# Transformer layers: stick-breaking, differential and softmax attention, experts, gated feed-forward

A Trainium2 kernel in Tile, and a series of changes to it. Each change is traced through the code, then its result is given.

The kernel keeps activations transposed, as eight tiles of 128 features by 512 tokens, and computes its dense products from high and low float32r parts with three matmuls each, in `mm3`. TensorE accumulates in eight PSUM banks that `ps` hands out in least-recently-used order within a ring, while ScalarE and VectorE evacuate, normalise and split the results, GpSimd takes some elementwise work, and weights stream in by DMA. In `mixer1` the function `weave` interleaves the code of three generators, which are stick-breaking attention, differential attention and the next projections. SBUF tiles come from tagged pools with fixed slot counts, and `Pool.tile` lets a pool's own count override the count written at the call. The framework derives the semaphores from each tile's reads and writes, and a tile keeps its slot from its first write to its last access.

## The inputs

The reference program's inputs, by name, type and shape:

~~~text
x: float32 [1, 512, 1024]
p: float32 [2, 1, 512, 256]
positions: int32 [1, 512]
g_mix: float32 [2, 1024]
w_in: float32 [2, 1024, 5120]
lam_q1: float32 [2, 64]
lam_k1: float32 [2, 64]
lam_q2: float32 [2, 64]
lam_k2: float32 [2, 64]
g_subln: float32 [2, 128]
w_br_a: float32 [2, 512, 1024]
w_br_b: float32 [2, 512, 1024]
w_o: float32 [2, 1024, 1024]
g_ffn: float32 [2, 1024]
w_router_group: float32 [2, 1024, 4]
b_router_group: float32 [2, 4]
w_router_expert: float32 [2, 1024, 32]
b_router_expert: float32 [2, 32]
w_exp_gate: float32 [2, 32, 1024, 256]
w_exp_up: float32 [2, 32, 1024, 256]
w_exp_down: float32 [2, 32, 256, 1024]
g_ple: float32 [2, 1024]
w_ple: float32 [2, 256, 1024]
w_ple_gate: float32 [2, 1024, 1024]
g_final: float32 [1024]
positions_2: int32 [1, 512]
ffn1_pre_g_2: float32 [1, 1024]
ffn1_post_g_2: float32 [1, 1024]
ffn1_w_gate_2: float32 [1, 1024, 2816]
ffn1_w_up_2: float32 [1, 1024, 2816]
ffn1_w_down_2: float32 [1, 2816, 1024]
mix_pre_g_2: float32 [1, 1024]
w_in_2: float32 [1, 1024, 4256]
b_gate_2: float32 [1, 2048]
q_norm_g_2: float32 [1, 384]
w_uq_2: float32 [1, 384, 768]
kv_norm_g_2: float32 [1, 256]
w_uk_2: float32 [1, 256, 512]
w_uv_2: float32 [1, 256, 512]
w_branch_a_2: float32 [1, 512, 1024]
w_branch_b_2: float32 [1, 512, 1024]
w_out_2: float32 [1, 1024, 1024]
mix_post_g_2: float32 [1, 1024]
ffn2_pre_g_2: float32 [1, 1024]
ffn2_post_g_2: float32 [1, 1024]
ffn2_w_gate_2: float32 [1, 1024, 2816]
ffn2_w_up_2: float32 [1, 1024, 2816]
ffn2_w_down_2: float32 [1, 2816, 1024]
~~~

## The kernel

This version passes the check below. Parts that the changes do not touch are left out, as marked.

~~~python
import math
from contextlib import ExitStack
from itertools import chain
import ml_dtypes
import numpy as np
import concourse.bass as bass
from concourse import mybir
F = mybir.dt.float32
R = mybir.dt.float32r
BF = mybir.dt.bfloat16
I32 = mybir.dt.int32
U32 = mybir.dt.uint32
AF = mybir.ActivationFunctionType
ALU = mybir.AluOpType
AX = mybir.AxisListType
S = 512
NT = 4
D = 1024
KT = 8
DEPTH = 2
EPS = 1e-6
NE = 32
CAP = 64
ROUNDS = S // CAP
NRAW, NMORE = 3, 2
NSPLIT, MSPLIT = 2, 3
NEGBIG = -1e30
BF16 = ml_dtypes.bfloat16
def _inv(theta, half):
    return (1.0 / (np.float32(theta) ** (np.arange(half, dtype=np.float32) / np.float32(half)))).astype(np.float32)
INV1 = (np.float32(500000.0) ** (-np.arange(0, 16, 2, dtype=np.float32) / np.float32(16))).astype(np.float32)
INV2 = _inv(500000.0, 8)
INVM = _inv(10000.0, 16)
def _cols(v):
    return np.ascontiguousarray(v.reshape(-1, 128).T)
def _stat(w, kt):
    m = w.shape[1] // 128
    return w.reshape(kt, 128, m, 128).transpose(2, 1, 0, 3).reshape(m, 128, kt * 128)
def _mov(w, kt):
    n = w.shape[1]
    return w.reshape(kt, 128, n).transpose(1, 0, 2).reshape(128, kt * n)
def _pair(a, b):
    return np.concatenate([a, b], axis=-1)
# ... lines 44 to 60 left out
def layouts(i):
# ... lines 62 to 68 left out
    def col(name, v):
        c = _cols(v)
        at[name] = (sum(x.shape[1] for x in vec), c.shape[1])
        vec.append(c)
# ... lines 73 to 134 left out
    return o, at
def weave(*parts):
    live = [[g, n, 0] for g, n in parts]
    while live:
        w = min(live, key=lambda w: (w[2] + 0.5) / w[1])
        w[2] += 1
        if next(w[0], live) is live:
            live.remove(w)
class Pool:
    def __init__(self, pool, bufs):
        self.pool, self.bufs = pool, bufs
    def tile(self, shape, dt, tag, name, bufs=1):
        return self.pool.tile(shape, dt, tag=tag, name=name, bufs=self.bufs.get(tag, bufs))
class Ahead:
    def __init__(self, b, gain=None, back=None, keep=None):
        self.b, self.gain, self.back, self.keep = b, gain, back, keep
        self.xs, self.xg, self.t = [], [], 0
    def tile(self, x, square=True, quick=False):
        b, nc, t = self.b, self.b.nc, self.t
        if self.gain is not None:
            g = b.g(self.gain)[:, t:t + 1]
            hi, lo = b.pair()
            if self.keep is None:
                if quick:
                    nc.vector.tensor_scalar(hi, x, g, None, op0=ALU.mult)
                else:
                    nc.scalar.activation(hi, x, AF.Copy, scale=g)
                nc.vector.scalar_tensor_tensor(lo, x, g, hi.bitcast(F), op0=ALU.mult, op1=ALU.subtract)
            else:
                f = self.keep.tile([128, S], F, tag="xg", name=b.name("xg"), bufs=KT)
                nc.vector.tensor_scalar(f, x, g, None, op0=ALU.mult)
                b.parts(f, hi, lo)
                self.xg.append(f)
            self.xs.append((hi, lo))
        if self.back is not None:
            nc.sync.dma_start(self.back[:, t], x)
        self.t += 1
        if square:
            self.square(t, x)
    def square(self, t, x):
        b, nc = self.b, self.b.nc
        if t == 0:
            self.sum = b.kp.tile([128, S], F, tag="ssq", name=b.name("ssq"), bufs=1)
            nc.scalar.activation(self.sum, x, AF.Square)
        else:
            sq = b.kp.tile([128, S], F, tag="ta", name=b.name("sq"), bufs=2)
            nc.scalar.activation(sq, x, AF.Square)
            if t == KT - 1:
                self.sums = [self.sum, sq]
            else:
                nc.vector.tensor_add(self.sum, self.sum, sq)
    def rstd(self):
        return self.b.rstd(self.sums, D)
class Store:
    def __init__(self, b, out):
        self.b, self.out, self.t = b, out, 0
    def square(self, t, x):
        pass
    def tile(self, x, square=True, quick=False):
        self.b.nc.sync.dma_start(self.out[:, self.t], x)
        self.t += 1
class Build:
    def __init__(self, tc, I, at, taps=None):
        self.tc, self.nc, self.I, self.at, self.taps = tc, tc.nc, I, at, taps
        self.ctx = ExitStack()
        self.uid = 0
        self.cp = self.ctx.enter_context(tc.tile_pool(name="const", bufs=1))
        self.pp = self.ctx.enter_context(tc.tile_pool(name="psum", bufs=1, space=bass.MemoryType.PSUM))
        self.used = [0] * 8
        self.banks(acc=2, s=3, t=3)
        self.dp = self.ctx.enter_context(tc.tile_pool(name="dram", bufs=1, space=bass.MemoryType.DRAM))
        self.xp = self.ctx.enter_context(tc.tile_pool(name="acts", bufs=1))
        self.wp = self.ctx.enter_context(tc.tile_pool(name="weights", bufs=1))
        self.kp = self.ctx.enter_context(tc.tile_pool(name="work", bufs=1))
        self.more, self.turn, self.sturn = None, 0, 0
        self.wide = False
        self.first, self.pieces = None, {}
        self.set_users, self.set_load = [], None
    def name(self, s):
        self.uid += 1
        return f"{s}_{self.uid}"
    def table(self, which):
        ins = self.nc.scalar.preload_act_table_set(which)
        for i in self.set_users:
            self.order(ins, i)
        if self.set_load is not None and not self.set_users:
            self.order(ins, self.set_load)
        self.set_users, self.set_load = [], ins
    def order(self, later, earlier):
        self.tc.add_manual_dep(later.ins, earlier.ins.name,
                               mybir.DependencyInfo(mybir.DependencyClass.NoSync, mybir.DependencyReason.DATA),
                               reason="table sets")
    def act(self, out, in_, func, **kw):
        ins = self.nc.scalar.activation(out, in_, func, **kw)
        self.order(ins, self.set_load)
        self.set_users.append(ins)
        return ins
    def tap(self, name, ap):
        if self.taps and name in self.taps:
            self.nc.sync.dma_start(self.taps[name], ap)
    def pool(self, ctx, name, side="left", **bufs):
        return Pool(ctx.enter_context(self.tc.tile_pool(name=self.name(name), bufs=1, side=side, reuse_waits="tile")), bufs)
    def xtile(self, name="x"):
        return self.xp.tile([128, S], F, tag="x", name=self.name(name), bufs=KT)
    def pair(self, name="xs"):
        return (self.xp.tile([128, S], R, tag="xh", name=self.name(name + "h"), bufs=KT),
                self.xp.tile([128, S], R, tag="xl", name=self.name(name + "l"), bufs=KT))
    def banks(self, **n):
        banks = iter(range(8))
        self.rings = {tag: [next(banks) for _ in range(k)] for tag, k in n.items()}
        self.rings["wide"] = self.rings["acc"] + self.rings["s"]
    def acc(self):
        return self.ps("wide" if self.wide else "acc")
    def ps(self, tag):
        bank = min(self.rings[tag], key=lambda i: self.used[i])
        self.used[bank] = max(self.used) + 1
        return self.pp.tile([128, 512], F, tag=f"bank{bank}", name=self.name(tag), bufs=1)
    def load(self, ap, ring=None):
        if self.first is not None:
            t, self.first = self.first, None
            return t
        if ring is None and self.more is not None:
            self.turn = (self.turn + 1) % (NRAW + NMORE)
        if ring == "more" or (ring is None and self.more is not None and self.turn >= NRAW):
            t = self.more.tile([128, 2048], F, tag="more", name=self.name("more"), bufs=NMORE)
        else:
            t = self.wp.tile([128, 2048], F, tag="raw", name=self.name("raw"), bufs=NRAW)
        n = ap.shape[-1]
        self.nc.sync.dma_start(t[:, :n], ap)
        return t
    def split(self, raw, c0, n, lo_eng=None):
# ... lines 266 to 270 left out
        hi = pool.tile([128, 1024], R, tag="whi", name=self.name("whi"), bufs=bufs)
        lo = pool.tile([128, 1024], R, tag="wlo", name=self.name("wlo"), bufs=bufs)
# ... lines 273 to 275 left out
        return hi, lo
    def parts(self, src, hi, lo, hi_eng=None, lo_eng=None):
        if (hi_eng or self.nc.scalar) is self.nc.scalar:
            self.nc.scalar.copy(hi, src)
        else:
            hi_eng.tensor_copy(hi, src)
        (lo_eng or self.nc.vector).tensor_sub(lo, src, hi.bitcast(F))
    def mm3(self, out, wh, wl, xh, xl, first, last):
        mm = self.nc.tensor.matmul
        mm(out, wh, xh, start=first, stop=False)
        mm(out, wh, xl, start=False, stop=False)
        mm(out, wl, xh, start=False, stop=last)
    def constants(self):
        nc, cp = self.nc, self.cp
        T = lambda shape, dt, name: cp.tile(shape, dt, name=name)
        def ld(name, dt=F, once=False):
            ap = self.I[name]
            t = T(list(ap.shape), dt, "in_" + name) if not once else self.kp.tile([128, 512], F, tag="ta", name=name, bufs=2)
            t = t[:, :ap.shape[1]]
            (nc.scalar if name == "vec" else nc.sync).dma_start(t, ap)
            return t
# ... lines 297 to 312 left out
    def lambdas(self):
        nc = self.nc
        lam = self.kp.tile([128, 512], F, tag="ta", name="lam", bufs=2)
        nc.sync.dma_start(lam, self.I["lam"])
        for l in range(DEPTH):
            lv = lam[:, l * 256:(l + 1) * 256].rearrange("p (a b d) -> p a b d", a=2, b=2)
            pr = lv[:, 0]
            nc.vector.tensor_mul(pr, pr, lv[:, 1])
            sm = self.cp.tile([128, 2], F, name=f"lamsm{l}")
            nc.vector.tensor_reduce(sm, pr, axis=AX.X, op=ALU.add)
            self.act(sm, sm, AF.Exp)
            lm = self.cp.tile([128, 2], F, name=f"lam{l}")
            init = 0.8 - 0.6 * math.exp(-0.3 * l)
            nc.vector.tensor_sub(lm[:, 0:1], sm[:, 0:1], sm[:, 1:2])
            nc.vector.tensor_scalar(lm[:, 1:2], lm[:, 0:1], init, -1.0, op0=ALU.add, op1=ALU.mult)
            self.lam.append(lm[:, 1:2])
    def angles(self, name, pos, inv, sign, rows, tile):
        nc = self.nc
        ang, ps = tile(F), tile(I32)
        nc.sync.dma_start(ps, self.I[pos])
        nc.vector.tensor_copy(ang, ps)
        col = lambda c: self.cst[:, c:c + 1]
        nc.vector.tensor_scalar(ang, ang, col(inv), None, op0=ALU.mult)
        co, si = tile(F), ps.bitcast(F)
        self.trig(ang, co, si, tile(F), tile(F))
        nc.vector.tensor_scalar(si, si, col(sign), None, op0=ALU.mult)
        if rows is not None:
            nc.vector.tensor_scalar(co, co, col(rows), col(rows + 1), op0=ALU.mult, op1=ALU.add)
        d = self.dp.tile([128, 2, S], F, name=self.name("angles"))
        nc.sync.dma_start(d[:, 0], co)
        nc.sync.dma_start(d[:, 1], si)
        self.tabs[name] = d
    def table_of(self, name, pool):
        t = pool.tile([128, 2, S], F, tag="tab" + name, name=self.name("tab"))
        self.nc.sync.dma_start(t, self.tabs[name])
        return t[:, 0], t[:, 1]
    def trig(self, ang, co, si, k, r):
# ... lines 350 to 361 left out
        nc.vector.tensor_scalar(r, r, pi, -pi, op0=ALU.min, op1=ALU.max)
        self.act(si, r, AF.Sin)
        nc.vector.tensor_scalar(r, r, math.pi / 2, None, op0=ALU.add)
        nc.vector.tensor_scalar(k, r, pi, -2 * math.pi, op0=ALU.is_gt, op1=ALU.mult)
        nc.vector.tensor_add(r, r, k)
        nc.vector.tensor_scalar(r, r, pi, -pi, op0=ALU.min, op1=ALU.max)
        self.act(co, r, AF.Sin)
    def g(self, name):
        a, n = self.at[name]
        return self.vec[:, a:a + n]
    def newton(self, m, shape):
        nc, pool = self.nc, self.kp
        i = pool.tile(shape, I32, tag="nwi", name=self.name("nwi"), bufs=2)
        y = pool.tile(shape, F, tag="nwy", name=self.name("nwy"), bufs=4)
        a = pool.tile(shape, F, tag="nwa", name=self.name("nwa"), bufs=2)
        nc.vector.tensor_scalar(i, m.bitcast(I32), 1, None, op0=ALU.arith_shift_right)
        V = nc.vector
        V.tensor_scalar(y.bitcast(I32), i, -1.0, float(0x5f374908), op0=ALU.mult, op1=ALU.add)
        V.scalar_tensor_tensor(a, y, -0.501 * 0.375, y, op0=ALU.mult, op1=ALU.mult)
        V.tensor_mul(a, a, m)
        V.scalar_tensor_tensor(y, a, 1.50187414 * 0.375, y, op0=ALU.add, op1=ALU.mult)
        V.scalar_tensor_tensor(a, y, 64 / 9, y, op0=ALU.mult, op1=ALU.mult)
        V.tensor_mul(a, a, m)
        V.scalar_tensor_tensor(a, a, -10 / 3, a, op0=ALU.add, op1=ALU.mult)
        V.scalar_tensor_tensor(y, a, 5.0, y, op0=ALU.add, op1=ALU.mult)
        return y
    def rstd(self, sums, n):
        nc, pool = self.nc, self.kp
        pm = self.ps("t")
        for i, ssum in enumerate(sums):
            for t in range(NT):
                nc.tensor.matmul(pm[:, t:t + 1], ssum[:, t * 128:(t + 1) * 128], self.ones[:, 0:1], start=(i == 0 and t == 0),
                                 stop=(i == len(sums) - 1), skip_group_check=True)
        m = pool.tile([128, NT], F, tag="rm", name=self.name("rm"), bufs=2)
        nc.vector.tensor_scalar(m, pm[:, 0:NT], 1.0 / n, EPS, op0=ALU.mult, op1=ALU.add)
        return self.newton(m, [128, NT])
    def spread(self, rcol, pool=None, tag="rb", scale=1.0):
        nc = self.nc
        pb = self.ps("t")
        for t in range(NT):
            nc.tensor.matmul(pb[:, t * 128:(t + 1) * 128], rcol[:, t:t + 1].to_broadcast([128, 128]), self.ident, start=True, stop=True)
        out = (pool or self.kp).tile([128, 512], F, tag=tag, name=self.name(tag), bufs=1 if pool else 2)
        nc.scalar.activation(out, pb, AF.Copy, scale=scale)
        return out
    def dense(self, acc, raw, c0, kt, xs, k0=0, first=True, last=True):
        done = 0
        while done < kt:
            n = min(kt - done, 8)
            wh, wl = self.pieces.pop((id(raw), c0), None) or self.split(raw, c0 + done * 128, n * 128)
            for j in range(n):
                k = done + j
                xh, xl = xs[k0 + k]
                s = slice(j * 128, (j + 1) * 128)
                self.mm3(acc, wh[:, s], wl[:, s], xh, xl, first and k == 0, last and k == kt - 1)
            done += n
    def both_dense(self, accs, raw, xs):
        ws = [self.pieces.pop((id(raw), i * 1024), None) or self.split(raw, i * 1024, 1024) for i in range(2)]
        for k in range(KT):
            for acc, (wh, wl) in zip(accs, ws):
                s = slice(k * 128, (k + 1) * 128)
                self.mm3(acc, wh[:, s], wl[:, s], *xs[k], k == 0, k == KT - 1)
    def to_tokens(self, acc, pool):
        nc = self.nc
        raw = pool.tile([128, 512], F, tag="tsp", name=self.name("raw2"), bufs=2)
# ... lines 426 to 430 left out
        return pt
    def values(self, pt, rcol, hi, lo):
        nc = self.nc
        for t in range(NT):
            src = pt[:, t * 128:(t + 1) * 128]
            h, l = hi(t), lo(t)
            if len(h.shape) == 3:
                src = src.rearrange("p (a b) -> p a b", a=h.shape[1])
            nc.scalar.activation(h, src, AF.Copy, scale=rcol[:, t:t + 1])
            nc.vector.scalar_tensor_tensor(l, src, rcol[:, t:t + 1], h.bitcast(F), op0=ALU.mult, op1=ALU.subtract)
    def roped(self, acc, scale, rb, tab, pool, tag):
        nc = self.nc
        T = lambda t: pool.tile([128, 512], F, tag=t, name=self.name(t), bufs=3)
        f, c = T("tsp"), T("ta")
        nc.vector.scalar_tensor_tensor(f, acc, scale, rb, op0=ALU.mult, op1=ALU.mult)
        pb = self.ps("t")
        nc.tensor.matmul(pb, self.swap, f, start=True, stop=True)
        nc.gpsimd.tensor_mul(c, f, tab[0])
        nc.vector.tensor_mul(f, pb, tab[1])
        nc.vector.tensor_add(f, f, c)
        return self.both(f, pool, tag)
    def both(self, f, pool, tag):
        hi = pool.tile([128, 512], R, tag=tag + "h", name=self.name(tag + "h"), bufs=4)
        lo = pool.tile([128, 512], R, tag=tag + "l", name=self.name(tag + "l"), bufs=4)
        self.parts(f, hi, lo, lo_eng=self.nc.gpsimd)
        return hi, lo
    def sticks(self, q, k, vs, m, pool, y):
        nc = self.nc
        mm = nc.tensor.matmul
        (qh, ql), (kh, kl) = q, k
        o = self.ps("o")
        heads = range(2)
        rows = [slice(64 * h, 64 * h + 64) for h in heads]
        sps = {}
        for kts in ((3, 2), (1,), (0,)):
            at, w = {}, 0
            for kt in kts:
                at[kt] = slice(w, w + S - kt * 128)
                w = at[kt].stop
            zs = [self.ps("s")[:, :w] for _ in heads]
            for kt, c in at.items():
                kk, qq = slice(kt * 128, kt * 128 + 128), slice(kt * 128, S)
                for i, (a, b) in enumerate(((kh, qh), (kh, ql), (kl, qh))):
                    for p, z in zip(rows, zs):
                        mm(z[:, c], a[p, kk], b[p, qq], start=(i + c.start == 0), stop=False, skip_group_check=True)
                for z in zs:
                    mm(z[:, c.start:c.start + 128], self.identb, self.notbefore, start=False, stop=True, skip_group_check=True)
            es = []
            for h, z in enumerate(zs):
                ta = pool.tile([128, 512], F, tag="ta", name=self.name("ta"), bufs=2)[:, :w]
                nc.scalar.activation(ta, z, AF.Abs)
                self.act(ta, ta, AF.Exp, scale=-1.0)
                self.act(ta, ta, AF.Ln, bias=1.0)
                sp = pool.tile([128, 512], F, tag="tsp", name=self.name("tsp"), bufs=2)[:, :w]
                nc.vector.scalar_tensor_tensor(sp, z, 0.0, ta, op0=ALU.max, op1=ALU.add)
                sh = pool.tile([128, w], R, tag=f"sph{kts[-1]}", name=self.name("sph"), bufs=2)
                sl = pool.tile([128, w], R, tag=f"spl{kts[-1]}", name=self.name("spl"), bufs=2)
                self.parts(sp, sh, sl, hi_eng=nc.vector)
                for x in (sh, sl):
                    mm(z, self.negtri, x, start=False, stop=True, skip_group_check=True)
                for kt, c in at.items():
                    for k2 in range(kt + 1, NT):
                        for x in sps[h, k2]:
                            mm(z[:, c.start + (k2 - kt) * 128:c.stop], self.negones, x, start=False, stop=True,
                               skip_group_check=True)
                    sps[h, kt] = sh[:, c], sl[:, c]
                e = pool.tile([128, 512], F, tag="tw", name=self.name("tw"), bufs=2)[:, :w]
                self.act(e, z, AF.Exp)
                es.append(e)
            for kt, c in at.items():
                for h, p in enumerate(rows):
                    v = vs[kt][:, (2 * m + h) * 64:(2 * m + h + 1) * 64]
                    mm(o[p, kt * 128:], v, es[h][:, c], start=(kt == NT - 1), stop=(kt == 0), skip_group_check=True)
            if kts[0] == 0:
                nc.scalar.copy(y, o)
            yield
    def differential(self, q, k, vs, lam, gs, pool, y):
        nc = self.nc
        mm = nc.tensor.matmul
        (qh, ql), (kh, kl) = q, k
        at = [pool.tile([128, 512], F, tag="u", name=self.name("at"), bufs=12) for _ in range(NT)]
        for qt in range(NT):
            n = 128 * (qt + 1)
            qq = slice(qt * 128, n)
            es = []
            st = pool.tile([128, 4], F, tag="dst", name=self.name("dst"), bufs=3)
            for m in range(2):
                p = slice(m * 64, m * 64 + 64)
                s = self.ps("s")[:, :n]
                self.mm3(s, qh[p, qq], ql[p, qq], kh[p, :n], kl[p, :n], True, True)
                mm(s[:, n - 128:], self.identb, self.later, start=False, stop=True, skip_group_check=True)
                nc.vector.tensor_reduce(st[:, m:m + 1], s, axis=AX.X, op=ALU.max, negate=True)
                e = pool.tile([128, 512], F, tag="ta", name=self.name("ta"), bufs=2)[:, :n]
                self.act(e, s, AF.Exp, bias=st[:, m:m + 1], accum_out=st[:, 2 + m:3 + m])
                es.append(e)
            rs = pool.tile([128, 2], F, tag="drs", name=self.name("drs"), bufs=2)
            nc.vector.reciprocal(rs, st[:, 2:4])
            nc.vector.tensor_mul(rs[:, 1:2], rs[:, 1:2], lam)
            nc.vector.tensor_scalar(es[1], es[1], rs[:, 1:2], None, op0=ALU.mult)
            a = pool.tile([128, 512], F, tag="tsp", name=self.name("tsp"), bufs=2)[:, :n]
            nc.vector.scalar_tensor_tensor(a, es[0], rs[:, 0:1], es[1], op0=ALU.mult, op1=ALU.add)
            pt = self.ps("t")
            for kt in range(qt + 1):
                nc.tensor.transpose(pt[:, kt * 128:(kt + 1) * 128], a[:, kt * 128:(kt + 1) * 128], self.ident)
            for kt in range(qt + 1):
                nc.scalar.copy(at[kt][:, qq], pt[:, kt * 128:(kt + 1) * 128])
            yield
        o = self.ps("t")
        for kt in range(NT):
            c = slice(kt * 128, S)
            mm(o[:, c], vs[kt], at[kt][:, c], start=(kt == 0), stop=(kt == NT - 1), skip_group_check=True)
        of = pool.tile([128, 512], F, tag="tw", name=self.name("tw"), bufs=2)
        nc.scalar.copy(of, o)
        sq = pool.tile([128, 512], F, tag="ta", name=self.name("ta"), bufs=2)
        nc.scalar.activation(sq, of, AF.Square)
        r = self.rstd([sq], 128)
        rb = self.spread(r, pool, "rbsub")
        nc.vector.scalar_tensor_tensor(y, of, gs, rb, op0=ALU.mult, op1=ALU.mult)
    def merge(self, ya, yb, back, pool, gates, branches, tile_of, rb, bias=None):
        nc = self.nc
        ys = []
        for src in (ya, yb):
            for m in range(4):
                hi = pool.tile([128, S], R, tag="yh", name=self.name("yh"), bufs=8)
                lo = pool.tile([128, S], R, tag="yl", name=self.name("yl"), bufs=8)
                self.parts(src[m], hi, lo)
                ys.append((hi, lo))
        x = [self.xtile() for _ in range(KT)]
# ... lines 559 to 563 left out
        for m in range(KT):
# ... lines 565 to 568 left out
            for i, yy in enumerate((ys[:4], ys[4:])):
                acc = tile_of(ga, i)
                g = self.sigmoid_of(acc, rb, pool, None if bias is None else bias[:, i * KT + m:i * KT + m + 1])
                acc2 = self.acc()
                self.dense(acc2, br, (m % 2) * 1024 + i * 512, 4, yy)
                nc.vector.tensor_mul(g, acc2, g)
                t.append(g)
            nc.gpsimd.tensor_add(t[0], t[0], t[1])
            hi = pool.tile([128, S], R, tag="mgh", name=self.name("mgh"), bufs=KT)
            lo = pool.tile([128, S], R, tag="mgl", name=self.name("mgl"), bufs=KT)
            self.parts(t[0], hi, lo)
            merged.append((hi, lo))
        return x, merged
    def mixer1(self, l, pre, back):
        nc, tc = self.nc, self.tc
        with ExitStack() as c0:
          with ExitStack() as c:
            pool = self.pool(c, "mix", ta=3, tsp=4, tw=2, **{f"sp{i}{k}": 2 for i in "hl" for k in range(3)})
            W = self.I["w_in"][l]
            xs = pre.xs
            r = pre.rstd()
            rb = self.spread(r)
            def tile_of(raw, half):
                acc = self.acc()
                self.dense(acc, raw, half * 1024, KT, xs)
                return acc
            U = lambda: pool.tile([128, 512], F, tag="u", name=self.name("u"), bufs=12)
            def values(c0, vs):
                vs += [U() for _ in range(NT)]
                for m in range(4):
                    if m % 2 == 0:
                        raw = self.load(W[c0 + m // 2])
                    pt = self.to_tokens(tile_of(raw, m % 2), pool)
                    for t in range(NT):
                        nc.scalar.activation(vs[t][:, m * 128:(m + 1) * 128], pt[:, t * 128:(t + 1) * 128], AF.Copy,
                                             scale=r[:, t:t + 1])
                    yield
            va, vb = [], []
            weave((values(0, va), 4))
            if l == 0:
                self.table("silu_and_others")
                self.angles("1", "pos", 0, 2, 3, lambda dt: pool.tile([128, 512], dt, tag="u", name=self.name("an"), bufs=12))
            self.table("natural_log_exp_and_others")
            if l == 0:
                self.lambdas()
            ya = [self.xtile("ya") for _ in range(4)]
            yb = [self.xtile("yb") for _ in range(4)]
            gs = pool.tile([128, 1], F, tag="gs", name=self.name("gs"), bufs=1)
            nc.vector.tensor_scalar(gs, self.g(f"g_subln{l}"), 1.0 - (0.8 - 0.6 * math.exp(-0.3 * l)), None, op0=ALU.mult)
            qks, qk2s, tab = {}, {}, []
            def queries(m):
                raw = self.load(W[2 + m])
                qk = qks[m] = []
                for i, sc in enumerate((0.125, 1.0)):
                    acc = tile_of(raw, i)
                    f = pool.tile([128, 512], F, tag="tsp", name=self.name("qkf"), bufs=2)
                    nc.vector.scalar_tensor_tensor(f, acc, sc, rb, op0=ALU.mult, op1=ALU.mult)
                    qk.append(self.both(f, pool, "qk"))
                    yield
                if m == 0:
                    tab.extend(self.table_of("1", pool))
                    yield from values(10, vb)
                raw = self.load(W[6 + m])
                qk = qk2s[m] = []
                for i, sc in enumerate((0.125, 1.0)):
                    qk.append(self.roped(tile_of(raw, i), sc, rb, tab, pool, "rk"))
                    yield
            self.banks(acc=2, s=4, t=1, o=1)
            weave((queries(0), 8))
            for m in range(4):
                ms = slice(m * 128, (m + 1) * 128)
                parts = [(self.sticks(*qks[m], va, m, pool, ya[m]), 3)]
                parts.append((self.differential(*qk2s[m], [v[:, ms] for v in vb], self.lam[l], gs, pool, yb[m]), 4))
                if m < 3:
                    parts.append((queries(m + 1), 4))
                weave(*parts)
          self.banks(acc=2, s=3, t=3)
          nxt = self.before_experts(l)
          with ExitStack() as c:
            pool = self.pool(c, "br")
            x, merged = self.merge(ya, yb, back, pool, lambda m: self.load(W[12 + m]), lambda m: self.load(self.I["w_br"][l, m]),
                                   tile_of, rb)
            for m in range(KT):
                if m % 2 == 0:
# ... lines 653 to 656 left out
                nxt.tile(x[m])
            self.wide = False
        return x, nxt
    def before_experts(self, l):
        nc = self.nc
        V = nc.vector
        self.ce = ExitStack()
        early = self.pool(self.ce, "early", "right")
        B = lambda shape, dt, tag, bufs=1: early.tile(shape, dt, tag=tag, name=self.name(tag), bufs=bufs)
# ... lines 666 to 687 left out
    def experts(self, l, pre, c):
        nc, tc = self.nc, self.tc
        mm = nc.tensor.matmul
        V = nc.vector
        W = self.I["w_ex"]
        pool = self.pool(c, "tok")
        P = lambda shape, dt, tag, bufs=1: pool.tile(shape, dt, tag=tag, name=self.name(tag), bufs=bufs)
        gates = self.kp.tile([128, 2, NT], F, tag="gates", name=self.name("gates"), bufs=1)
        wr, fold36 = self.router
        xg, xs = pre.xg, pre.xs
        with ExitStack() as c2:
            late = self.pool(c2, "late")
            T = lambda shape, dt, tag, bufs=1: late.tile(shape, dt, tag=tag, name=self.name(tag), bufs=bufs)
# ... lines 701 to 711 left out
            L = T([128, NT, 36], F, "L")
# ... lines 713 to 715 left out
            G, E = L[:, :, 0:4], L[:, :, 4:36]
# ... lines 717 to 788 left out
        rows = self.dp.tile([2 * S, D], F, name=self.name("rows"))
        ep = self.pool(c, "exp")
        P = lambda shape, dt, tag, bufs=1: ep.tile(shape, dt, tag=tag, name=self.name(tag), bufs=bufs)
# ... lines 792 to 799 left out
        def gather(n, rk):
# ... lines 801 to 805 left out
            xe = [self.xp.tile([128, n, 128], R, tag=tags[0], name=self.name("xe"), bufs=KT) for k in range(KT)]
# ... lines 807 to 822 left out
            return oh, xe, steps()
        def expert(xe, raws, hs, y, act):
            acc = self.ps("acc")
            for k in range(KT):
# ... lines 827 to 866 left out
        GR = 4
# ... lines 868 to 908 left out
    def combine(self, x, gates, rows, nxt):
        nc = self.nc
        mm = nc.tensor.matmul
        with ExitStack() as c:
            pool = self.pool(c, "comb")
            dg = pool.tile([128, NT, 2, 128], F, tag="dgg", name=self.name("dgg"))
# ... lines 915 to 917 left out
            for t in range(NT):
                yt = pool.tile([128, 2, D], F, tag="yt", name=self.name("yt"), bufs=3)
                nc.sync.dma_start(yt, rows[t * 256:(t + 1) * 256].rearrange("(p k) d -> p k d", k=2))
                for half in range(2):
# ... lines 922 to 930 left out
                    if t == NT - 1:
                        for j in range(4):
                            nxt.tile(x[half * 4 + j])
    def kept(self):
        return self.dp.tile([128, KT, S], F, name=self.name("back"))
    def sigmoid_of(self, acc, rb, pool, bias=None):
        g = pool.tile([128, S], F, tag="tg", name=self.name("tg"), bufs=4)
# ... lines 938 to 943 left out
    def embed(self, l, c):
# ... lines 945 to 948 left out
        for t in range(2):
            pf = pool.tile([128, S], F, tag="pf", name=self.name("pf"), bufs=2)
            nc.sync.dma_start(pf, self.I["pT"][l, :, t])
            hi = pool.tile([128, S], R, tag="ph", name=self.name("ph"), bufs=2)
            lo = pool.tile([128, S], R, tag="pl", name=self.name("pl"), bufs=2)
# ... lines 954 to 956 left out
        for m in range(KT):
            acc = self.acc()
            self.dense(acc, pw, m * 256, 2, ps)
            e = pool.tile([128, S], F, tag="emb", name=self.name("emb"), bufs=KT)
# ... lines 961 to 964 left out
    def ple(self, l, x, emb, pre, nxt):
        nc = self.nc
        with ExitStack() as c:
# ... lines 968 to 971 left out
            for m in range(KT):
# ... lines 973 to 977 left out
                nxt.tile(x[m])
            self.wide = False
    def final_norm(self, x, pre, nxt):
        rb = self.spread(pre.rstd())
        g = self.g("g_final")
        for t in range(KT):
            self.nc.vector.scalar_tensor_tensor(x[t], x[t], g[:, t:t + 1], rb, op0=ALU.mult, op1=ALU.mult)
            nxt.tile(x[t])
    def post_norm(self, x, f, pre, gname, half, nxt):
        nc = self.nc
        rb = self.spread(pre.rstd(), scale=0.5 if half else 1.0)
        g = self.g(gname)
        for t in range(KT):
            nc.vector.scalar_tensor_tensor(f[t], f[t], g[:, t:t + 1], rb, op0=ALU.mult, op1=ALU.mult)
            (nc.gpsimd if t % 2 == 0 and t else nc.vector).tensor_add(x[t], x[t], f[t])
            nxt.tile(x[t], False, t < 2)
        for t in range(KT):
            nxt.square(t, x[t])
    def ffn(self, x, n, pre, nxt):
        nc = self.nc
        V = nc.vector
        NH = 22
        with ExitStack() as c:
            pool = self.pool(c, "ffn")
            xs = pre.xs
            rb = self.spread(pre.rstd())
            self.table("silu_and_others")
            self.wide = True
            hs = []
            for m in range(NH):
                raw = self.load(self.I[n + "_gu"][m])
                ag, au = self.acc(), self.acc()
                if m == 0:
                    self.both_dense((ag, au), raw, xs)
                else:
                    self.dense(ag, raw, 0, KT, xs)
                    self.dense(au, raw, 1024, KT, xs)
                a = self.kp.tile([128, S], F, tag="ta", name=self.name("a"), bufs=2)
                V.tensor_mul(a, ag, rb)
                self.act(a, a, AF.Silu)
                nc.gpsimd.tensor_mul(a, a, rb)
                V.tensor_mul(a, au, a)
                hi = pool.tile([128, S], R, tag="hh", name=self.name("hh"), bufs=NH)
                lo = pool.tile([128, S], R, tag="hl", name=self.name("hl"), bufs=NH)
                self.parts(a, hi, lo)
                hs.append((hi, lo))
            if n == "ffn1":
                for a in (("m", "pos_2", 5, 6, None), ("2", "pos_2", 1, 2, 3)):
                    self.angles(*a, lambda dt: pool.tile([128, 512], dt, tag="an", name=self.name("an"), bufs=5))
            fs, sums = [], Ahead(self)
            for m in range(KT):
                acc = self.acc()
                for i in range(2):
                    raw = self.load(self.I[n + "_dn"][m, i])
                    self.dense(acc, raw, 0, 11, hs, k0=11 * i, first=i == 0, last=i == 1)
                f = self.xp.tile([128, S], F, tag="xh", name=self.name("f"), bufs=KT)
                sums.square(m, acc)
                nc.scalar.copy(f, acc)
                fs.append(f)
            self.wide = False
            self.post_norm(x, fs, sums, n + "_post_g", True, nxt)
    def softmax_head(self, q, k, rows, vst, h, scale, pool, y, yb, cnt=None, neg=None):
        nc = self.nc
        V = nc.vector
        mm = nc.tensor.matmul
        (qh, ql), (kh, kl) = q, k
        T = lambda shape, dt, tag, bufs: pool.tile(shape, dt, tag=tag, name=self.name(tag), bufs=bufs)
# ... lines 1045 to 1082 left out
    def mixer2(self, pre, back, nxt):
        nc, tc = self.nc, self.tc
        V = nc.vector
        with ExitStack() as c0:
          xs = pre.xs
          with ExitStack() as c:
            pool = self.pool(c, "mix", ta=3, tsp=4)
            cm = c.enter_context(ExitStack())
            ck = c.enter_context(ExitStack())
            mla, mlak = self.pool(cm, "mla"), self.pool(ck, "mlak", "right")
            T = lambda shape, dt, tag, bufs: pool.tile(shape, dt, tag=tag, name=self.name(tag), bufs=bufs)
            M = lambda shape, dt, tag, bufs: mla.tile(shape, dt, tag=tag, name=self.name(tag), bufs=bufs)
            MK = lambda shape, dt, tag, bufs: mlak.tile(shape, dt, tag=tag, name=self.name(tag), bufs=bufs)
            U = lambda shape: T(shape, R, "u", 8)
            self.table("natural_log_exp_and_others")
            cosr, sinr = self.table_of("m", mla)
            self.wide = True
            def tile_of(raw, half):
                acc = self.acc()
                self.dense(acc, raw, half * 1024, KT, xs)
                return acc
            cs, norms = {}, {}
            for m in range(6):
                if m % 2 == 0:
                    raw = self.load(self.I["m_c"][m // 2])
                if m == 0:
                    two = self.acc(), self.acc()
                    self.both_dense(two, raw, xs)
                    r = pre.rstd()
                    rb = self.spread(r)
                acc = two[m] if m < 2 else tile_of(raw, m % 2)
                if m != 2:
                    name, t, n = ("q", m - 3, 3) if m > 2 else ("kv", m, 2)
                    cf = T([128, S], F, "tsp", 3)
                    V.tensor_mul(cf, acc, rb)
                    if t == 0:
                        ssq = self.kp.tile([128, S], F, tag="ssq", name=self.name("ssq"), bufs=1)
                        nc.scalar.activation(ssq, cf, AF.Square)
                    else:
                        sq = T([128, S], F, "ta", 3)
                        nc.scalar.activation(sq, cf, AF.Square)
                        nc.gpsimd.tensor_add(ssq, ssq, sq)
                    hi, lo = (M([128, S], R, "cs", 6) if m > 2 else self.xp.tile([128, S], R, tag="x", name=self.name("cs"), bufs=KT)
                              for _ in range(2))
# ... lines 1127 to 1146 left out
            vst = [[U([128, 4, 128]) for _ in range(2)] for _ in range(NT)]
            def store(pt, rc, vst, m):
                self.values(pt, rc, lambda t: vst[t][m // 2][:, 2 * (m % 2):2 * (m % 2) + 2, 0:64],
                            lambda t: vst[t][m // 2][:, 2 * (m % 2):2 * (m % 2) + 2, 64:128])
# ... lines 1151 to 1158 left out
            def split96(f, A=T):
                hi, lo = A([128, S], R, "qkh", 4), A([128, S], R, "qkl", 4)
                self.parts(f[r96], hi[r96], lo[r96], lo_eng=nc.gpsimd)
                return hi, lo
            def queries(m):
                acck = self.acc()
                self.dense(acck, ukv, m * 256, 2, cs["kv"])
                yield
                for i in range(2):
                    h = 2 * m + i
                    kf = T([128, S], F, "tsp", 3)
                    p = slice(64 * i, 64 * i + 64)
                    V.tensor_mul(kf[0:64], acck[p], rkb[p])
                    nc.gpsimd.tensor_copy(kf[64:96], kr[64:96])
                    ks[h] = split96(kf, MK)
                    acc = self.acc()
                    self.dense(acc, uq[h // 4], (h % 4) * 384, 3, cs["q"])
                    yield
                    qf = T([128, S], F, "tsp", 3)
                    V.tensor_mul(qf, acc, rqb)
                    t1 = T([128, S], F, "ta", 3)
                    nc.gpsimd.tensor_mul(t1[64:96], qf[96:128], sinr[96:128])
                    V.tensor_mul(qf[64:96], qf[64:96], cosr[64:96])
                    V.tensor_add(qf[64:96], qf[64:96], t1[64:96])
                    qs[h] = split96(qf)
                    yield
            def head(h):
                return self.softmax_head(qs[h], ks[h], r96, vst, h, 96 ** -0.5, pool, oa[h // 2], 64 * (h % 2)), 4
# ... lines 1187 to 1193 left out
            M = lambda shape, dt, tag, bufs: dil.tile(shape, dt, tag=tag, name=self.name(tag), bufs=bufs)
# ... lines 1195 to 1198 left out
            def values():
                for m in range(4):
                    if m % 2 == 0:
                        raw = self.load(self.I["m_d"][4 + m // 2])
                    store(self.to_tokens(tile_of(raw, m % 2), pool), r, vst2, m)
                    yield
            def queries2(m):
                raw = self.load(self.I["m_d"][m])
                qk = qks[m] = []
                for i, sc in enumerate((0.125, 1.0)):
                    qk.append(self.roped(tile_of(raw, i), sc, rb, tab, pool, "qk"))
                    yield
            def head2(m, i):
                return self.softmax_head(*qks[m], slice(64 * i, 64 * i + 64), vst2, 2 * m + i, 1.0, pool, ob[m], 64 * i,
                                         cnt, neg), 4
# ... lines 1214 to 1216 left out
            M2 = lambda shape, dt, tag, bufs: dil2.tile(shape, dt, tag=tag, name=self.name(tag), bufs=bufs)
# ... lines 1218 to 1226 left out
          with ExitStack() as c:
# ... lines 1228 to 1231 left out
            for m in range(KT):
# ... lines 1233 to 1236 left out
                f = self.xp.tile([128, S], F, tag="xh", name=self.name("f"), bufs=KT)
# ... lines 1238 to 1243 left out
def program(tc, I, O, at, taps=None, stop=None):
    b = Build(tc, I, at, taps)
    nc = tc.nc
    with b.ctx:
# ... lines 1248 to 1258 left out
        def begin(pre):
            for t in range(KT):
                pre.tile(x[t], False)
            for t in range(KT):
                pre.square(t, x[t])
            return pre
        def second(x, pre):
            back = b.kept()
            nxt = Ahead(b, "mix_pre_g", back)
            b.ffn(x, "ffn1", pre, nxt)
            pre = Ahead(b, "ffn2_pre_g")
            x = b.mixer2(nxt, back, pre)
            b.ffn(x, "ffn2", pre, Store(b, O["out"]))
# ... lines 1272 to 1292 left out
def kernel(**inputs):
# ... lines 1294 to 1298 left out
    I = {k: nc.dram_tensor(f"in_{k}_dram", v.shape, mybir.dt.from_np(v.dtype), kind="ExternalInput").ap()
         for k, v in lay.items()}
    O = {"out": nc.dram_tensor("out_0_dram", (128, KT, S), F, kind="ExternalOutput").ap()}
# ... lines 1302 to 1307 left out
~~~

## The check

Each version is built for the chip and then run in the instruction-level simulator with its race detector on. The run must end, and the outputs must be finite and agree with the reference within bounds. A version can fail by a data race (a PSUM bank conflict among them), a semaphore race, a deadlock, NaN or inf, wrong values, a read of memory that it has not written, or a refusal by the build. The simulator fills memory that was never written with NaN and refuses most reads of bytes that still belong to an earlier tile. Tile gives a tile its slot at its first write; tiles of one tag take their slots in the order in which the code first writes them, while other ready work may be reordered; a deadlock over slots is found when the kernel is built.

## Change 1, to the kernel above

~~~diff
--- before.py
+++ after.py
@@ -509,31 +509,43 @@
         mm = nc.tensor.matmul
         (qh, ql), (kh, kl) = q, k
         at = [pool.tile([128, 512], F, tag="u", name=self.name("at"), bufs=12) for _ in range(NT)]
-        for qt in range(NT):
-            n = 128 * (qt + 1)
-            qq = slice(qt * 128, n)
+        for qts in ((0, 1), (2,), (3,)):
+            cols, w = {}, 0
+            for qt in qts:
+                cols[qt] = slice(w, w + 128 * (qt + 1))
+                w = cols[qt].stop
+            ss = [self.ps("s")[:, :w] for _ in range(2)]
+            for qt, c in cols.items():
+                n = 128 * (qt + 1)
+                qq = slice(n - 128, n)
+                for i, (a, b) in enumerate(((qh, kh), (qh, kl), (ql, kh))):
+                    for j, s in enumerate(ss):
+                        p = slice(j * 64, j * 64 + 64)
+                        mm(s[:, c], a[p, qq], b[p, :n], start=(i + c.start == 0), stop=False, skip_group_check=True)
+                for s in ss:
+                    mm(s[:, c.stop - 128:c.stop], self.identb, self.later, start=False, stop=True, skip_group_check=True)
+            st = pool.tile([128, 3, len(qts), 2], F, tag=f"dst{len(qts)}", name=self.name("dst"), bufs=2)
             es = []
-            st = pool.tile([128, 4], F, tag="dst", name=self.name("dst"), bufs=3)
-            for m in range(2):
-                p = slice(m * 64, m * 64 + 64)
-                s = self.ps("s")[:, :n]
-                self.mm3(s, qh[p, qq], ql[p, qq], kh[p, :n], kl[p, :n], True, True)
-                mm(s[:, n - 128:], self.identb, self.later, start=False, stop=True, skip_group_check=True)
-                nc.vector.tensor_reduce(st[:, m:m + 1], s, axis=AX.X, op=ALU.max, negate=True)
-                e = pool.tile([128, 512], F, tag="ta", name=self.name("ta"), bufs=2)[:, :n]
-                self.act(e, s, AF.Exp, bias=st[:, m:m + 1], accum_out=st[:, 2 + m:3 + m])
+            for j, s in enumerate(ss):
+                e = pool.tile([128, 512], F, tag="ta", name=self.name("ta"), bufs=2)
+                for i, (qt, c) in enumerate(cols.items()):
+                    nc.vector.tensor_reduce(st[:, 0, i, j:j + 1], s[:, c], axis=AX.X, op=ALU.max, negate=True)
+                    self.act(e[:, c], s[:, c], AF.Exp, bias=st[:, 0, i, j:j + 1], accum_out=st[:, 1, i, j:j + 1])
                 es.append(e)
-            rs = pool.tile([128, 2], F, tag="drs", name=self.name("drs"), bufs=2)
-            nc.vector.reciprocal(rs, st[:, 2:4])
-            nc.vector.tensor_mul(rs[:, 1:2], rs[:, 1:2], lam)
-            nc.vector.tensor_scalar(es[1], es[1], rs[:, 1:2], None, op0=ALU.mult)
-            a = pool.tile([128, 512], F, tag="tsp", name=self.name("tsp"), bufs=2)[:, :n]
-            nc.vector.scalar_tensor_tensor(a, es[0], rs[:, 0:1], es[1], op0=ALU.mult, op1=ALU.add)
+            nc.vector.reciprocal(st[:, 2], st[:, 1])
+            nc.vector.tensor_scalar(st[:, 2, :, 1:2], st[:, 2, :, 1:2], lam, None, op0=ALU.mult)
+            a = pool.tile([128, 512], F, tag="tsp", name=self.name("tsp"), bufs=2)
             pt = self.ps("t")
-            for kt in range(qt + 1):
-                nc.tensor.transpose(pt[:, kt * 128:(kt + 1) * 128], a[:, kt * 128:(kt + 1) * 128], self.ident)
-            for kt in range(qt + 1):
-                nc.scalar.copy(at[kt][:, qq], pt[:, kt * 128:(kt + 1) * 128])
+            for i, (qt, c) in enumerate(cols.items()):
+                nc.vector.tensor_scalar(es[1][:, c], es[1][:, c], st[:, 2, i, 1:2], None, op0=ALU.mult)
+                nc.vector.scalar_tensor_tensor(a[:, c], es[0][:, c], st[:, 2, i, 0:1], es[1][:, c], op0=ALU.mult, op1=ALU.add)
+                for kt in range(qt + 1):
+                    k = slice(c.start + kt * 128, c.start + kt * 128 + 128)
+                    nc.tensor.transpose(pt[:, k], a[:, k], self.ident)
+            for i, (qt, c) in enumerate(cols.items()):
+                for kt in range(qt + 1):
+                    k = slice(c.start + kt * 128, c.start + kt * 128 + 128)
+                    nc.scalar.copy(at[kt][:, qt * 128:qt * 128 + 128], pt[:, k])
             yield
         o = self.ps("t")
         for kt in range(NT):
@@ -638,7 +650,7 @@
             for m in range(4):
                 ms = slice(m * 128, (m + 1) * 128)
                 parts = [(self.sticks(*qks[m], va, m, pool, ya[m]), 3)]
-                parts.append((self.differential(*qk2s[m], [v[:, ms] for v in vb], self.lam[l], gs, pool, yb[m]), 4))
+                parts.append((self.differential(*qk2s[m], [v[:, ms] for v in vb], self.lam[l], gs, pool, yb[m]), 3))
                 if m < 3:
                     parts.append((queries(m + 1), 4))
                 weave(*parts)
~~~

The differential attention now scores query tiles 0 and 1 together in one `s` bank per map, interleaves the two maps' matmuls, keeps its statistics in one `st` tile and yields three times. Two things are to be checked: whether each column range of a shared `s` bank overwrites then accumulates under a single `start`, and whether `ta`, `s` and `t` slots free up in the woven order.

For `(0, 1)`, `cols` gives query tile 0 columns 0:128 and tile 1 columns 128:384; `(2,)` and `(3,)` hold one range from column 0. Each map has its own bank in `ss`, and `start=(i + c.start == 0)` is true only for the first matmul into each bank. The Trainium skill, "PSUM — Partial Sum Buffer", says that such a matmul clears the written bits of the whole bank on the quadrants it writes, here all four, and that later matmuls overwrite where a bit is clear and add where it is set. Tile 1's first product therefore overwrites 128:384; the other products and `self.later` add.

A `differential` step holds two of four `s` banks, two of three `ta` slots and the single `t` bank, and has read them all before its `yield`. A `sticks` step ends its `s` and `ta` tiles likewise, and `roped` reads `pb` within one step. In the tail, `nc.scalar.copy(of, o)` ends `o` before `rstd` takes the `t` bank. In code order every first write finds a free slot.

Verdict: it passes the check.

Result: the version passed the check.

## Change 2, to the kernel above

~~~diff
--- before.py
+++ after.py
@@ -583,7 +583,7 @@
         nc, tc = self.nc, self.tc
         with ExitStack() as c0:
           with ExitStack() as c:
-            pool = self.pool(c, "mix", ta=3, tsp=4, tw=2, **{f"sp{i}{k}": 2 for i in "hl" for k in range(3)})
+            pool = self.pool(c, "mix", ta=3, tsp=4, tw=2, **{f"sp{i}{k}": (2, 2, 1, 1)[k] for i in "hl" for k in range(NT)})
             W = self.I["w_in"][l]
             xs = pre.xs
             r = pre.rstd()
@@ -637,7 +637,7 @@
             weave((queries(0), 8))
             for m in range(4):
                 ms = slice(m * 128, (m + 1) * 128)
-                parts = [(self.sticks(*qks[m], va, m, pool, ya[m]), 3)]
+                parts = [(self.sticks(*qks[m], va, m, pool, ya[m]), 6)]
                 parts.append((self.differential(*qk2s[m], [v[:, ms] for v in vb], self.lam[l], gs, pool, yb[m]), 4))
                 if m < 3:
                     parts.append((queries(m + 1), 4))
~~~

The slot counts of the `sph` and `spl` tags become two, two, one and one for indices 0 to 3, and the weight of `sticks` in `weave` goes from three to six. Two things are to be checked: whether the slots of `sph2` and `spl2` hold both heads' tiles until their last reads, and whether the new interleaving leaves every shared slot and bank releasable.

`Pool.tile` passes `self.bufs.get(tag, bufs)`, so the written `bufs=2` gives way to the pool's new count: `sph2` and `spl2` have one slot each. In group `(3, 2)` both heads use `sph2`. Head 0's `sh` takes the slot and stays in `sps` until the `self.negones` matmuls of group `(0,)`. Head 1's `sh`, first written by `self.parts` in group `(3, 2)`, waits for that slot. `spl2` is short as well, but `parts` writes `hi` first.

`weave` runs group `(3, 2)`, `differential`, `queries`, group `(1,)`, the other two again, then group `(0,)`. Each of these `sticks` and `differential` steps takes two of four `s` banks in rotation, so head 0's `z` has the same bank in all three groups. Group `(0,)` needs it from group `(1,)`, whose `z` ends with `self.act(e, z, AF.Exp)`. That `e` has tag `tw` and must be first written after head 1's `e` of group `(3, 2)`. This `e` needs `mm(z, self.negtri, x, ...)` on head 1's `sh`, which is still waiting. The circle is closed.

Verdict: it deadlocks.

Result: the version deadlocked.

~~~text
DeadlockException: Deadlock detected!
Tile sph_149_786 (needed by I-788, InstTensorCopy from kernel.py::281) is waiting for a slot of tag 'sph2' of pool 'mix_36' (bufs=1); all of that tag's slots are held by sph_144_770.
Tile s_172_868 (needed by I-870, InstMatmult from kernel.py::475) is waiting for a slot of tag 'bank3' of pool 'psum' (bufs=1); all of that tag's slots are held by s_141_747.
Tile s_197_978 (needed by I-980, InstMatmult from kernel.py::475) is waiting for a slot of tag 'bank2' of pool 'psum' (bufs=1); all of that tag's slots are held by s_171_867.
Tile s_210_1032 (needed by I-1033, InstMatmult from kernel.py::285) is waiting for a slot of tag 'bank4' of pool 'psum' (bufs=1); all of that tag's slots are held by s_184_916.
[cut]
~~~

## Change 3, to the kernel above

~~~diff
--- before.py
+++ after.py
@@ -155,10 +155,7 @@
             g = b.g(self.gain)[:, t:t + 1]
             hi, lo = b.pair()
             if self.keep is None:
-                if quick:
-                    nc.vector.tensor_scalar(hi, x, g, None, op0=ALU.mult)
-                else:
-                    nc.scalar.activation(hi, x, AF.Copy, scale=g)
+                nc.scalar.activation(hi, x, AF.Copy, scale=g)
                 nc.vector.scalar_tensor_tensor(lo, x, g, hi.bitcast(F), op0=ALU.mult, op1=ALU.subtract)
             else:
                 f = self.keep.tile([128, S], F, tag="xg", name=b.name("xg"), bufs=KT)
~~~

Where `keep` is None, `Ahead.tile` now computes `hi` with a ScalarE copy scaled by `g`, where `quick` calls formerly used VectorE; the parameter stays in the signature. Two things are to be checked: whether `hi` can take its `xh` slot from `post_norm`'s `f` tiles without a circular wait, and whether `hi` holds the rounded product that `lo` is computed against.

In `ffn` the eight `f` tiles fill tag `xh`, whose count is `KT`, 8; their first writes come after the last `dense` that reads `xs`, the tag's earlier holders. At step `t` of `post_norm` the last read of `f[t]` is the `tensor_add(x[t], x[t], f[t])`, one line ahead of `nxt.tile`. At that point `7 - t` later `f` tiles and `t` earlier `hi` tiles hold seven slots, and `hi` takes the eighth. The ScalarE write waits for the add; the add needs `x[t]`, `f[t]` and, through `f[t]`, `rb`, and none of these waits for a `hi` that `nxt` writes. The wait runs one way.

`nc.scalar.activation(hi, x, AF.Copy, scale=g)` stores `x` times the per-partition `g` in a float32r tile. The Trainium skill, "ScalarE: Activation LUTs", says that such a scale is an ACTIVATE operand and that copy is in every table set, so the call needs no `self.order`. `lo` subtracts the stored `hi.bitcast(F)` from `x * g`, and the framework orders that read behind the write, so `lo` is the remainder of exactly that rounding.

Verdict: it passes the check.

Result: the version passed the check.
